# A change to a kernel

A Trainium2 kernel in Tile. Each change is traced through the code before it is run; then its result is given, and at the end why.

## The inputs

From the reference program:

~~~python
D_MODEL = 2048
BATCH = 1
SEQ = 256
DEPTH = 4
CHUNK = 64
Q_BLOCK = 128
N_MIXERS = 3
N_A = (DEPTH + 2) // 3
N_B = (DEPTH + 1) // 3
N_C = DEPTH // 3
PLE_DIM = 256
ROPE_THETA = 10000.0
EPS = 1e-6
DA_HEAD_DIM = 128
DA_V_DIM = 2 * DA_HEAD_DIM
DA_HEADS = D_MODEL // DA_V_DIM
DA_WIDTH = DA_HEADS * DA_V_DIM
MLA_NOPE = 128
MLA_ROPE = 64
MLA_V = 128
MLA_HEADS = D_MODEL // MLA_V
MLA_Q_RANK = 512
MLA_KV_RANK = 512
MLA_WIDTH = MLA_HEADS * MLA_V
LRU_WIDTH = D_MODEL
LRU_BLOCKS = 8
LRU_BLOCK = LRU_WIDTH // LRU_BLOCKS
CONV_WIDTH = 4
LRU_C = 8.0
F32 = jnp.float32
DEPTH_2 = 2
N_A_LAYERS = DEPTH_2 // 2
N_B_LAYERS = DEPTH_2 - N_A_LAYERS
SSD_EXPAND = 2
SSD_D_INNER = SSD_EXPAND * D_MODEL
SSD_HEAD_DIM = 64
SSD_N_HEADS = SSD_D_INNER // SSD_HEAD_DIM
SSD_N_GROUPS = 8
SSD_HEADS_PER_GROUP = SSD_N_HEADS // SSD_N_GROUPS
SSD_D_STATE = 128
SSD_CONV_W = 4
SSD_CHUNK = 256
SSD_BC_DIM = SSD_N_GROUPS * SSD_D_STATE
SSD_CONV_DIM = SSD_D_INNER + 2 * SSD_BC_DIM
def setup_inputs(seed=0):
    out = dict(first_inputs(seed))
    for name, value in second_inputs(seed + 1).items():
        if name != "x":
            out[name + "_2"] = value
    return out
def setup_inputs(seed=0):
    import zlib
    import numpy as np
    out = dict(_drawn_inputs(seed))
    spreads = {}
    factors = {'a_lambda_k1': 5.25,
     'a_lambda_q2': 3.025,
     'b_cq_norm': 8.0,
     'b_ckv_norm': 8.0,
     'b_q_nope_norm': 8.0,
     'b_q_rope_norm': 8.0,
     'b_k_nope_norm': 8.0,
     'b_k_rope_norm': 8.0,
     'c_b_a': 41.33,
     'c_b_x': 8.0,
     'ple_norm': 3.669,
     'ada_b_2': 8.0,
     'ln_g_2': 3.936,
     'ln_b_2': 4.018,
     'a_conv_b_2': 8.0,
     'a_D_2': 64.0,
     'a_norm_g_2': 26.151}
    for name, (base, spread) in spreads.items():
        noise = np.random.default_rng([zlib.crc32(name.encode()), seed]).standard_normal(out[name].shape)
        drawn = base * np.exp(spread * noise) if base else spread * noise
        out[name] = __import__('jax').numpy.asarray(drawn.astype(out[name].dtype))
    for name, factor in factors.items():
        out[name] = (out[name] * factor).astype(out[name].dtype)
    return out
~~~

## The kernel

This version passes the check below. Parts that the changes do not touch are left out, as marked.

~~~python
import math
from contextlib import ExitStack
import numpy as np
import concourse.bass as bass
import concourse.tile as tile
from concourse import mybir
from concourse.masks import make_identity
F32 = mybir.dt.float32
F32R = mybir.dt.float32r
I32 = mybir.dt.int32
BF16 = mybir.dt.bfloat16
AF = mybir.ActivationFunctionType
ALU = mybir.AluOpType
AX = mybir.AxisListType
P = 128
T = 256
D = 2048
EPS = 1e-6
EPS2 = 1e-5
ALPHA = 4.0 ** 0.25
BIG = 1e30
TWO_PI = 2.0 * math.pi
MAGIC = 12582912.0
WARM = 16
URGENT = 1000
_VEC_SPEC = [
# ... lines 27 to 32 left out
_VOFF = {}
_NV = 0
# ... lines 35 to 37 left out
_ROW_SPEC = [
# ... lines 39 to 41 left out
_ROFF = {}
_NR = 0
# ... lines 44 to 46 left out
_WEIGHTS = {
# ... lines 48 to 66 left out
def _cuts(name):
    return _WEIGHTS[name]
# ... lines 69 to 75 left out
        for k0 in range(0, kts, s):
# ... lines 77 to 83 left out
def _slopes():
    n = 24
    s = 2.0 ** (-8.0 * np.arange(1, n + 1) / n)
    return s.reshape(3, 8).astype(np.float32)
# ... lines 88 to 103 left out
    def f(a):
        return np.asarray(a)
    def cols(a):
        return f(a).reshape(-1, P).T
    vec = np.zeros((P, _NV), np.float32)
# ... lines 109 to 136 left out
    def __init__(self, gen, wait):
        self.gen, self.wait, self.done = gen, wait, False
    def step(self):
        try:
            self.wait = next(self.gen)
        except StopIteration:
            self.done = True
class Weight:
    def __init__(self, ap, name):
        self.ap, (self.kts, self.widths, self.step) = ap, _cuts(name)
    def part(self, n0, n, k0, k1):
        step = self.step or max(1, 2048 // n)
        c0 = k0 // step * step
        c1 = min(self.kts, c0 + step)
        assert k1 <= c1
        o = self.kts * P * n0 + c0 * P * n
        v = self.ap[o:o + (c1 - c0) * P * n].rearrange("(p k n) -> p k n", p=P, n=n)
        return v[:, k0 - c0:k1 - c0, :]
class Build:
    def __init__(self, ctx, tc, I, out):
        self.tc, self.nc, self.I, self.out = tc, tc.nc, I, out
        E = ctx.enter_context
        self.cp = E(tc.tile_pool(name="cp", bufs=1))
        self.sp = E(tc.tile_pool(name="sp", bufs=19))
        self.xp = E(tc.tile_pool(name="xp", bufs=4))
        self.wp = E(tc.tile_pool(name="wp", bufs=3))
        self.hp = E(tc.tile_pool(name="hp", bufs=3))
        self.tp = E(tc.tile_pool(name="tp", bufs=6))
        self.mp = E(tc.tile_pool(name="mp", bufs=4))
        self.rp = E(tc.tile_pool(name="rp", bufs=1))
        self.pa = E(tc.tile_pool(name="pa", bufs=2, space=bass.MemoryType.PSUM))
        self.pb = E(tc.tile_pool(name="pb", bufs=4, space=bass.MemoryType.PSUM))
        self.dp = E(tc.tile_pool(name="dp", bufs=1, space=bass.MemoryType.DRAM))
        self.phase = ExitStack()
        self.ap_ = self.phase.enter_context(tc.tile_pool(name="ada", bufs=1))
        self.jobs = []
        self.early = []
        self.late = False
        self.bg = []
# ... lines 176 to 179 left out
    def W(self, name, layer=0):
        return Weight(self.I[name][layer], name)
    def slot(self, dt=F32):
        return self.sp.tile([P, 4, T], dt, name="s", tag="s")
    def duo(self, x=False):
        if x:
            p = self.xp.tile([P, 4, 2, T], F32R, name="x", tag="x")
            return p[:, :, 0, :], p[:, :, 1, :], p
        return self.slot(F32R), self.slot(F32R)
    def tmp(self, n=512):
        t = self.tp.tile([P, 512], F32, name="t", tag="t")
        return t[:, :n]
    def small(self, shape):
        n = int(np.prod(shape[1:]))
        t = self.mp.tile([P, 16], F32, name="m", tag="m", bufs=32)
        v = t[:shape[0], :n]
        if len(shape) == 3:
            v = v.rearrange("p (a b) -> p a b", a=shape[1])
        return v
    def ps(self):
        return self.pb.tile([P, 512], F32, name="ps", tag="ps")
    def vec(self, name, i=0, n=1):
        o = _VOFF[name] + i
        return self.vecs[:, o:o + n]
    def row_load(self, dst, name, i, n, eng=None):
        o = _ROFF[name] + i
        (eng or self.nc.scalar).dma_start(out=dst, in_=self.I["row"][:, o:o + n].to_broadcast([P, n]))
    def go(self, gen, wait=0):
        j = Job(gen, wait)
        if wait <= 0:
            j.step()
        if not j.done:
            self.jobs.append(j)
        return j
    def ktick(self):
        for j in list(self.jobs):
            if j.done:
                continue
            j.wait -= 1
            if j.wait <= 0:
                j.step()
        self.jobs = [j for j in self.jobs if not j.done]
    def finish(self, *jobs):
        todo = [j for j in jobs if not j.done]
        while todo:
            for j in todo:
                j.step()
            todo = [j for j in todo if not j.done]
        self.jobs = [j for j in self.jobs if not j.done]
    def chunk_tick(self):
        self.bg_acc += self.bg_rate
        while self.bg and self.bg_acc >= 1.0:
            self.bg_acc -= 1.0
            self.bg.pop(0)()
    def load(self, src, kt, n):
        w = self.wp.tile([P, 4, 512], F32, name="w", tag="w")
        v = w[:, :, :].rearrange("p a b -> p (a b)")[:, :kt * n].rearrange("p (a b) -> p a b", a=kt)
        self.nc.sync.dma_start(out=v, in_=src)
        return v
    def split(self, w, kt, n):
        nc = self.nc
        parts = []
        half = max(1, min(kt, 1024 // n))
        for k0 in range(0, kt, half):
            k1 = min(kt, k0 + half)
            m = (k1 - k0) * n
            src = w[:, k0:k1, :].rearrange("p a b -> p (a b)")
            hi = self.hp.tile([P, 1024], F32R, name="hi", tag="hi")
            nc.scalar.activation(hi[:, :m], src, AF.Copy)
            lo = self.hp.tile([P, 1024], F32R, name="lo", tag="lo")
            nc.vector.tensor_tensor(out=lo[:, :m], in0=src, in1=hi[:, :m].bitcast(F32), op=ALU.subtract)
            for k in range(k1 - k0):
                parts.append((hi[:, k * n:(k + 1) * n], lo[:, k * n:(k + 1) * n]))
        return parts
    def chunks(self, W, kts, n0, n, merged=False):
        step = max(1, 2048 // n)
        cuts = list(range(0, kts, step)) + [kts]
        if len(self.early) == 4:
            cuts.insert(1, step // 2)
        for k0, k1 in zip(cuts[:-1], cuts[1:]):
            src = W.part(n0, n, k0, k1)
            with self.tc.high_priority(offset=self.ahead):
                if self.early:
                    self.early.pop(0)()
                w = self.load(src, k1 - k0, n)
                parts = self.split(w, k1 - k0, n)
            for k in range(k0, k1):
                yield k, parts[k - k0]
                if not merged or k % 2:
                    self.ktick()
            self.chunk_tick()
    def matB(self, W, kts, n0, n, x, outs):
        nt = (n + P - 1) // P
        for k, (hi, lo) in self.chunks(W, kts, n0, n):
            xh, xl = x(k)
            for i in range(nt):
                c0, c1 = i * P, min(n, (i + 1) * P)
                o, first, last = outs[i]
                for p, (a, b) in enumerate(((hi, xh), (hi, xl), (lo, xh))):
                    self.nc.tensor.matmul(
                        out=o, lhsT=a[:, c0:c1], rhs=b,
                        start=(k == 0 and p == 0 and first), stop=(k == kts - 1 and p == 2 and last))
    def accB(self):
        a = self.pa.tile([P, 2, 512], F32, name="acc", tag="acc")
        outs = [(a[:, i // 2, T * (i % 2):T * (i % 2) + T], i % 2 == 0, i % 2 == 1) for i in range(4)]
        return a, outs
    def groupB(self, W, kts, n0, x):
        a, outs = self.accB()
        self.matB(W, kts, n0, 512, x, outs)
        return a
    def matM(self, W, kts, n0, x):
        a = self.pa.tile([P, 2, 512], F32, name="acc", tag="acc")
        for k, (hi, lo) in self.chunks(W, kts, n0, 256, True):
            xh, _ = x(k)
            xx = x.pair(k)
            for i in range(2):
                c = slice(i * P, (i + 1) * P)
                self.nc.tensor.matmul(out=a[:, i, :], lhsT=hi[:, c], rhs=xx, start=(k == 0), stop=False)
                self.nc.tensor.matmul(out=a[:, i, :T], lhsT=lo[:, c], rhs=xh, start=False, stop=(k == kts - 1))
        return a
    def join(self, a, out):
        u = self.tmp().rearrange("p (a t) -> p a t", a=2)
        self.nc.scalar.activation(u, a[:, :, T:], AF.Copy)
        self.nc.vector.tensor_tensor(out=out, in0=a[:, :, :T], in1=u, op=ALU.add)
    def halves(self, W, kts, n0, x, out):
        for b in range(2):
            v = out[:, 2 * b:2 * b + 2, :]
            self.join(self.matM(W, kts, n0 + 256 * b, x), v)
            yield b, v
    def matA(self, W, kts, n0, n, x, outs=None):
        a = None
        if outs is None:
            a = self.pa.tile([P, 2, 512], F32, name="acc", tag="acc")
            outs = [a[:, t, :] for t in range(2)]
        for k, (hi, lo) in self.chunks(W, kts, n0, n):
            xh, xl = x(k)
            for t in range(2):
                s = slice(t * P, (t + 1) * P)
                for p, (b, w) in enumerate(((xh, hi), (xl, hi), (xh, lo))):
                    self.nc.tensor.matmul(
                        out=outs[t][:, :n], lhsT=b[:, s], rhs=w,
                        start=(k == 0 and p == 0), stop=(k == kts - 1 and p == 2))
        return a
    @staticmethod
    def xsel(slots, make=None):
        def f(k):
            j = k // 4
            if slots[j] is None:
                slots[j] = make(j)
            return slots[j][0][:, k % 4, :], slots[j][1][:, k % 4, :]
        f.pair = lambda k: slots[k // 4][2][:, k % 4].rearrange("p a t -> p (a t)")
        return f
    @staticmethod
    def four(a):
        return a.rearrange("p b (a t) -> p (b a) t", a=2)
    @staticmethod
    def flat(s):
        return s.rearrange("p a b -> p (a b)")
    def hilo(self, src, x=False):
        nc = self.nc
        d = self.duo(x)
        hi, lo = d[:2]
        nc.scalar.activation(hi, src, AF.Copy)
        nc.vector.tensor_tensor(out=lo, in0=src, in1=hi.bitcast(F32), op=ALU.subtract)
        return d
    def hilo_scaled(self, src, gcol, x=False):
        nc = self.nc
        d = self.duo(x)
        hi, lo = d[:2]
        for i in range(4):
            nc.scalar.activation(hi[:, i, :], src[:, i, :], AF.Copy, scale=gcol(i))
            nc.vector.scalar_tensor_tensor(
                out=lo[:, i, :], in0=src[:, i, :], scalar=gcol(i), in1=hi[:, i, :].bitcast(F32),
                op0=ALU.mult, op1=ALU.subtract)
        return d
    def sumsq_add(self, acc, src):
        nc = self.nc
        sq = self.slot()
        nc.scalar.activation(sq, src, AF.Square)
        f = self.flat(sq)
        if acc is None:
            acc = self.rp.tile([P, 512], F32, name="ssacc", tag="ssacc", bufs=3)
            nc.gpsimd.tensor_tensor(out=acc, in0=f[:, :512], in1=f[:, 512:], op=ALU.add)
        else:
            nc.gpsimd.tensor_tensor(out=acc, in0=acc, in1=f[:, :512], op=ALU.add)
            nc.gpsimd.tensor_tensor(out=acc, in0=acc, in1=f[:, 512:], op=ALU.add)
        return acc
    def colsum(self, out, acc):
        nc = self.nc
        ps = self.ps()
        for b in range(4):
            nc.tensor.transpose(ps[:, b * P:(b + 1) * P], acc[:, b * P:(b + 1) * P], self.ident)
        nc.vector.tensor_reduce(
            out=out, in_=ps.rearrange("p (h t f) -> p t h f", h=2, t=2), axis=AX.XY, op=ALU.add)
    def rpow(self, out, in_):
        n = 1
        for d in in_.shape[1:]:
            n *= d
        h = self.mhalf[:in_.shape[0], :n]
        if len(in_.shape) == 3:
            h = h.rearrange("p (a b) -> p a b", a=in_.shape[1])
        self.nc.gpsimd.tensor_tensor(out=out, in0=in_, in1=h, op=ALU.pow)
    def rms_r(self, acc, dim, eps):
        m = self.small([P, 2])
        if len(acc.shape) == 3:
            q = self.small([P, 2, 2])
            self.nc.gpsimd.tensor_tensor(out=q, in0=acc[:, 0:2, :], in1=acc[:, 2:4, :], op=ALU.add)
            self.nc.gpsimd.tensor_tensor(out=m, in0=q[:, 0, :], in1=q[:, 1, :], op=ALU.add)
        else:
            self.colsum(m, acc)
        self.nc.gpsimd.tensor_scalar(out=m, in0=m, scalar1=1.0 / dim, scalar2=eps, op0=ALU.mult, op1=ALU.add)
        r = self.rp.tile([P, 2], F32, name="r", tag="r", bufs=6)
        self.rpow(r, m)
        return r
    def bcast_tok(self, r, ps=None):
        ps = self.ps()[:, :T] if ps is None else ps
        for t in range(2):
            self.nc.tensor.transpose(ps[:, t * P:(t + 1) * P], r[:, t:t + 1].to_broadcast([P, P]), self.ident)
        return ps
    def norm_job(self, acc, rb=True):
        st = {}
        def g():
            st["r"] = self.rms_r(acc(), D, EPS)
            if not rb:
                return
            yield 3
            b = self.rp.tile([P, T], F32, name="rb", tag="rb", bufs=2)
            self.nc.vector.tensor_copy(out=b, in_=self.bcast_tok(st["r"]))
            st["rb"] = b
        wait, self.norm_wait = self.norm_wait, 8
        return self.go(g(), wait), st
    def setup(self):
        nc, cp, I = self.nc, self.cp, self.I
        self.h = [cp.tile([P, 4, T], F32, name=f"h{j}") for j in range(4)]
        self.ones = cp.tile([P, P], F32, name="ones")
        with self.tc.high_priority(offset=10000):
            nc.vector.memset(self.ones, 1.0)
            warm = self.ps()
            for i in range(WARM):
                nc.tensor.matmul(out=warm[:, :P], lhsT=self.ones, rhs=self.ones, start=(i == 0), stop=(i == WARM - 1))
        self.vecs = cp.tile([P, _NV], F32, name="vecs")
        posi = cp.tile([P, 2], I32, name="posi")
        self.x0 = [self.slot() for _ in range(4)]
        def load_h(j):
            nc.sync.dma_start(out=self.x0[j], in_=I["xT"][:, 4 * j:4 * j + 4, :])
        def load_first():
            load_h(0)
            nc.scalar.dma_start(out=self.vecs[:, :64], in_=I["vec"][:, :64])
        def load_rest():
            load_h(3)
            nc.sync.dma_start(out=posi, in_=I["pos"])
            nc.sync.dma_start(out=self.vecs[:, 64:], in_=I["vec"][:, 64:])
            self.inv = self.tmp(96)
            self.row_load(self.inv, "inv", 0, 96, nc.sync)
        self.early = [load_first, lambda: load_h(1), lambda: load_h(2), load_rest]
        self.mhalf = cp.tile([P, 16], F32, name="mhalf")
        nc.vector.memset(self.mhalf, -0.5)
        self.ident = cp.tile([P, P], F32, name="ident")
        make_identity(nc, self.ident)
        self.mask = cp.tile([P, P], BF16, name="mask")
        nc.vector.memset(self.mask, 0.0)
        nc.vector.memset(self.mask[0:1, 0:64], -BIG)
        self.ones16 = cp.tile([P, 64], BF16, name="ones16")
        nc.vector.memset(self.ones16, 1.0)
        self.pos = cp.tile([P, 2], F32, name="posf")
        self.posi = posi
    def lambdas(self):
        nc = self.nc
        lr = self.flat(self.slot())
        self.row_load(lr, "a_lambda_q1", 0, 1024)
# ... lines 450 to 453 left out
        nc.vector.tensor_tensor(out=prv[:, 1], in0=v[:, 2], in1=v[:, 3], op=ALU.mult)
        s = self.small([P, 4])
        nc.vector.tensor_reduce(out=s, in_=pr.rearrange("p (a e) -> p a e", a=4), axis=AX.X, op=ALU.add)
        e = self.small([P, 4])
        nc.scalar.activation(e, s, AF.Exp)
        self.nlam = self.cp.tile([P, 2], F32, name="nlam")
# ... lines 460 to 464 left out
    def rope_base(self):
# ... lines 466 to 472 left out
        self.sin = self.cp.tile([P, 2, n], F32, name="sin")
        self.cos = self.cp.tile([P, 2, n], F32, name="cos")
# ... lines 475 to 477 left out
        for dst, off, add in ((self.sin, 0.0, 0.0), (self.cos, 0.25, math.pi / 2)):
# ... lines 479 to 486 left out
            if add:
                nc.vector.tensor_scalar(out=r, in0=r, scalar1=add, scalar2=None, op0=ALU.add)
            nc.vector.tensor_scalar(out=r, in0=r, scalar1=3.141592, scalar2=-3.141592, op0=ALU.min, op1=ALU.max)
            nc.scalar.activation(dst, r, AF.Sin)
    def rope_tab(self, space, g, off, half):
        nc = self.nc
        C = space[:, 0, :].rearrange("p (t a b) -> p t a b", t=2, a=2)
        S = space[:, 1, :].rearrange("p (t a b) -> p t a b", t=2, a=2)
        g = g.rearrange("p (a b) -> p a b", a=2)
        for t in range(2):
            for a in range(2):
                nc.gpsimd.tensor_tensor(out=C[:, t, a, :], in0=self.cos[:, t, off:off + half], in1=g[:, a, :], op=ALU.mult)
                nc.vector.scalar_tensor_tensor(
                    out=S[:, t, a, :], in0=self.sin[:, t, off:off + half], scalar=(-1.0 if a == 0 else 1.0),
                    in1=g[:, 1 - a, :], op0=ALU.mult, op1=ALU.mult)
        return C, S
    def rope_apply(self, out, x, C, S, t, nh, half):
        nc = self.nc
        c = C[:, t].unsqueeze(1).to_broadcast([P, nh, 2, half])
        u = self.tmp(nh * 2 * half).rearrange("p (h a b) -> p h a b", h=nh, a=2)
        nc.gpsimd.tensor_tensor(out=u, in0=x, in1=c, op=ALU.mult)
        for a in range(2):
            s = S[:, t, a, :].unsqueeze(1).to_broadcast([P, nh, half])
            nc.vector.tensor_tensor(out=out[:, :, a, :], in0=x[:, :, 1 - a, :], in1=s, op=ALU.mult)
        nc.vector.tensor_tensor(out=out, in0=out, in1=u, op=ALU.add)
    def head_r(self, ss, r2d, r, eps, shape):
        nc = self.nc
        t, n = shape
        a = self.small([P, t, n])
        nc.gpsimd.tensor_tensor(out=a, in0=ss, in1=r2d.unsqueeze(2).to_broadcast([P, t, n]), op=ALU.mult)
        nc.gpsimd.tensor_scalar(out=a, in0=a, scalar1=1.0, scalar2=eps, op0=ALU.mult, op1=ALU.add)
        b = self.small([P, t, n])
        self.rpow(b, a)
        o = self.small([P, t, n])
        nc.gpsimd.tensor_tensor(out=o, in0=b, in1=r.unsqueeze(2).to_broadcast([P, t, n]), op=ALU.mult)
        return o
    def r2d(self, r, dim):
        q = self.rp.tile([P, 2], F32, name="r2", tag="r", bufs=6)
        self.nc.gpsimd.tensor_tensor(out=q, in0=r, in1=r, op=ALU.mult)
        self.nc.gpsimd.tensor_scalar(out=q, in0=q, scalar1=1.0 / dim, scalar2=0.0, op0=ALU.mult, op1=ALU.add)
        return q
    def tok(self, j):
        return self.flat(self.h[j]).rearrange("p (t n) -> p t n", t=2)
    def turn(self, ht):
        out = []
        for b in range(2):
            pt = self.ps()
            for i in range(2):
                for t in range(2):
                    self.nc.tensor.transpose(
                        pt[:, i * T + t * P:i * T + (t + 1) * P],
                        ht[:, t, (2 * b + i) * P:(2 * b + i + 1) * P], self.ident)
            out.append(pt)
        return out
    def gates(self, W, n0, x, rb=None):
        v = self.slot()
        for b, t in self.halves(W, 16, n0, x, v):
            if rb is not None:
                self.nc.vector.tensor_tensor(
                    out=t, in0=t, in1=rb.unsqueeze(1).to_broadcast([P, 2, T]), op=ALU.mult)
            self.nc.scalar.activation(t, t, AF.Silu)
        return v
    def gated(self, v, o):
        nc = self.nc
        hi, lo = self.duo()
        for b in range(2):
            s = slice(2 * b, 2 * b + 2)
            nc.vector.tensor_tensor(out=v[:, s, :], in0=v[:, s, :], in1=o[:, s, :], op=ALU.mult)
            nc.scalar.activation(hi[:, s, :], v[:, s, :], AF.Copy)
            nc.vector.tensor_tensor(out=lo[:, s, :], in0=v[:, s, :], in1=hi[:, s, :].bitcast(F32), op=ALU.subtract)
        return hi, lo
    def prep_first(self, src, gname, goff):
        st = {"acc": None}
        def f(j):
            v = self.hilo_scaled(src[j], lambda i: self.vec(gname, goff + 4 * j + i), True)
            st["acc"] = self.sumsq_add(st["acc"], src[j])
            return v
        return f, lambda: st["acc"]
    def prep(self, gname, goff, x=False):
        nc = self.nc
        st, jobs, out = {}, {}, {}
        def g(j):
            if "ss" not in st:
                st["ss"] = self.rp.tile([P, 4, 2], F32, name="ss", tag="ss", bufs=2)
            ht = self.tok(j)
            for t in range(2):
                sq = self.tmp()
                nc.scalar.activation(sq, ht[:, t, :], AF.Square, accum_out=st["ss"][:, j, t:t + 1])
            yield 3
            pts = self.turn(ht)
            d = self.duo(x)
            hi, lo = d[:2]
            for i in range(4):
                pv, gv = pts[i // 2][:, T * (i % 2):T * (i % 2) + T], self.vec(gname, goff + 4 * j + i)
                nc.scalar.activation(hi[:, i, :], pv, AF.Copy, scale=gv)
                nc.vector.scalar_tensor_tensor(
                    out=lo[:, i, :], in0=pv, scalar=gv, in1=hi[:, i, :].bitcast(F32), op0=ALU.mult, op1=ALU.subtract)
            out[j] = d
        def f(j):
            jobs[j] = self.go(g(j))
        def make(j):
            self.finish(jobs[j])
            return out[j]
        return f, make, lambda: st["ss"]
    def prep_modulated(self, layer):
        nc = self.nc
        jobs, out = {}, {}
        def g(j):
            yield 3
            pts = self.turn(self.tok(j))
            d = self.duo(True)
            hi, lo = d[:2]
            for i in range(4):
# ... lines 600 to 604 left out
                nc.vector.tensor_scalar(out=t, in0=pv, scalar1=sc, scalar2=sh, op0=ALU.mult, op1=ALU.add)
                nc.scalar.activation(hi[:, i, :], t, AF.Copy)
                nc.vector.tensor_tensor(out=lo[:, i, :], in0=t, in1=hi[:, i, :].bitcast(F32), op=ALU.subtract)
            out[j] = d
        def f(j):
            jobs[j] = self.go(g(j))
        def make(j):
            self.finish(jobs[j])
            return out[j]
        return f, make
    def out_proj(self, W, kts, y, prep, make=None):
        self.bg_rate = 0.57
        for j in range(4):
            a = self.matA(W, kts, 512 * j, 512, self.xsel(y, make))
            h = self.flat(self.h[j])
            self.nc.vector.tensor_tensor(out=h, in0=h, in1=self.flat(a), op=ALU.add)
            prep(j)
    def ple(self, i, make, acc, nxt):
        nc = self.nc
        pr = self.slot()
        nc.scalar.dma_start(out=pr[:, 0:2, :], in_=self.I["pT"][i])
        ph = self.slot(F32R)
        nc.scalar.activation(ph[:, 0:2, :], pr[:, 0:2, :], AF.Copy)
        nc.vector.tensor_tensor(out=ph[:, 2:4, :], in0=pr[:, 0:2, :], in1=ph[:, 0:2, :].bitcast(F32), op=ALU.subtract)
        Wg, Wp = self.W("ple_w_gate", i), self.W("ple_w_proj", i)
# ... lines 630 to 647 left out
    def layer_a(self, layer, j, x, acc, prep):
        nc = self.nc
        W = self.W("a_w_in", j)
        li = 0.8 - 0.6 * math.exp(-0.3 * layer)
        scale = P ** -0.5
        st = {}
        nj, nst = self.norm_job(acc, rb=False)
        K, Q, V, SG, RQ, Y = {}, {}, {}, {}, {}, {}
        self.bg_rate = 0.45
        def tables():
            if "k" not in st:
# ... lines 659 to 666 left out
                gs = self.rp.tile([P, 2], F32, name="gs", tag="gs", bufs=2)
# ... lines 668 to 670 left out
        def turned(which, a, t):
            C, S = st[which]
            x4 = a[:, t, :].rearrange("p (h a b) -> p h a b", h=4, a=2)
            u, v = self.tmp(), self.tmp()
            u4 = u.rearrange("p (h a b) -> p h a b", h=4, a=2)
            v4 = v.rearrange("p (h a b) -> p h a b", h=4, a=2)
            nc.vector.tensor_tensor(out=u4, in0=x4, in1=C[:, t].unsqueeze(1).to_broadcast([P, 4, 2, 64]), op=ALU.mult)
            nc.vector.tensor_tensor(
                out=v4, in0=x4[:, :, ::-1, :], in1=S[:, t].unsqueeze(1).to_broadcast([P, 4, 2, 64]), op=ALU.mult)
            nc.vector.tensor_tensor(out=v, in0=v, in1=u, op=ALU.add)
            return v
        def qk(which, dst, g, a, wait):
# ... lines 683 to 689 left out
            if which == "q":
                rs = self.rp.tile([P, 2, 2, 4], F32, name="rq", tag="rq", bufs=3)
# ... lines 692 to 798 left out
            def value():
                a = self.matA(W, 16, 2 * D + 512 * g, 512, x)
                v = self.flat(self.slot()).rearrange("p (t n) -> p t n", t=2)
                for t in range(2):
                    nc.scalar.activation(v[:, t, :], a[:, t, :], AF.Copy, scale=nst["r"][:, t:t + 1])
                V[g] = v
            def gate():
                a = self.matA(W, 16, 3 * D + 512 * g, 512, x)
                v = self.flat(self.slot()).rearrange("p (t n) -> p t n", t=2)
                for t in range(2):
                    nc.scalar.activation(v[:, t, :], a[:, t, :], AF.Silu, scale=nst["r"][:, t:t + 1])
                SG[g] = v
# ... lines 811 to 814 left out
        def close(i):
            self.finish(*heads[i])
            return Y.pop(i)
        return self.out_proj(self.W("a_w_out", j), 16, [None] * 4, prep, close)
    def layer_b(self, layer, x, acc, prep):
        nc = self.nc
        W = self.W("b_w_in")
# ... lines 822 to 825 left out
        st = {}
        self.bg_rate = 0.0
        def tables():
            tabs = self.slot()
            gr = self.tmp(P)
            self.row_load(gr[:, :64], "b_k_rope_norm", 0, 64)
            self.row_load(gr[:, 64:], "b_q_rope_norm", 0, 64)
            st["k"] = self.rope_tab(tabs[:, 0:2, :P], gr[:, :64], 64, 32)
            st["q"] = self.rope_tab(tabs[:, 0:2, P:], gr[:, 64:], 64, 32)
            st["kpe"] = tabs[:, 3, :]
        def latent(n, gname, av):
# ... lines 837 to 846 left out
            keep = self.rp.tile([P, 2], F32, name="rl", tag="rl", bufs=2)
            nc.gpsimd.tensor_copy(out=keep, in_=rr.rearrange("p a b -> p (a b)"))
            lat[n][1] = keep
        def kpe(kp):
# ... lines 851 to 876 left out
            nc.scalar.activation(st["kpe"], kpp[:, :T], AF.Copy)
        def latents(n, gname):
            v = self.slot()
            for _ in self.halves(W, 16, 512 * n, x, v):
                pass
            return self.go(latent(n, gname, v))
# ... lines 883 to 891 left out
        def nope(a, rq, hw):
            o = []
            for t in range(2):
                qn = self.tmp(2 * P)
                nc.vector.tensor_tensor(
                    out=qn.rearrange("p (h e) -> p h e", h=2),
                    in0=a[:, t, :2 * hw].rearrange("p (h e) -> p h e", h=2)[:, :, :P],
                    in1=rq[:, t, :].unsqueeze(2).to_broadcast([P, 2, P]), op=ALU.mult)
                o.append(qn)
            return o
        def nope_T(qns, gname, dst, c0):
            pt = self.ps()
            for t in range(2):
                for h in range(2):
                    nc.tensor.transpose(
                        pt[:, h * T + t * P:h * T + (t + 1) * P], qns[t][:, h * P:(h + 1) * P], self.ident)
            nc.scalar.activation(self.flat(dst[:, c0:c0 + 2, :]), pt, AF.Copy, scale=self.vec(gname))
# ... lines 909 to 1019 left out
        def gate(q):
            a = self.ps()
            self.matB(W, 16, 1088 + 256 * q, 256, x, [(a[:, :T], True, False), (a[:, T:], False, True)])
            if q % 2 == 0:
                sg[q // 2] = self.slot()
            t = sg[q // 2][:, 2 * (q % 2):2 * (q % 2) + 2, :]
            nc.vector.tensor_tensor(
                out=t, in0=a.rearrange("p (a b) -> p a b", a=2), in1=nst["rb"].unsqueeze(1).to_broadcast([P, 2, T]), op=ALU.mult)
            nc.scalar.activation(t, t, AF.Silu)
        def close(j):
            self.finish(pairs[2 * j], pairs[2 * j + 1])
            hi, lo = self.slot(F32R), self.slot(F32R)
            o = oT.pop(j)
            for b in range(2):
                v = slice(2 * b, 2 * b + 2)
                nc.vector.tensor_tensor(out=o[:, v, :], in0=o[:, v, :], in1=sg[j][:, v, :], op=ALU.mult)
                nc.scalar.activation(hi[:, v, :], o[:, v, :], AF.Copy)
                nc.vector.tensor_tensor(out=lo[:, v, :], in0=o[:, v, :], in1=hi[:, v, :].bitcast(F32), op=ALU.subtract)
            return hi, lo
        def heads(m):
            u = self.go(uq(m, self.matA(Wuq, 4, 384 * m, 384, xq)))
            k = self.go(ukv(m, self.matA(Wukv, 4, 512 * m, 512, xkv)))
            pend[m] = (u, k)
            pairs[m] = self.go(pair(m), 11)
# ... lines 1044 to 1053 left out
    def softplus(self, out, x, neg, tmps):
# ... lines 1055 to 1068 left out
        nc.vector.scalar_tensor_tensor(out=out, in0=u, scalar=2.0, in1=z, op0=ALU.mult, op1=ALU.add)
    def conv4(self, dst, src, wname, nct, ct, bias):
        nc = self.nc
        nc.scalar.activation(dst, src, AF.Identity, bias=bias, scale=self.vec(wname, 3 * nct + ct))
        for s in (1, 2, 3):
            nc.vector.scalar_tensor_tensor(
                out=dst[:, s:], in0=src[:, :T - s], scalar=self.vec(wname, (3 - s) * nct + ct), in1=dst[:, s:],
                op0=ALU.mult, op1=ALU.add)
    def layer_c(self, layer, x, acc, prep):
        nc = self.nc
        W = self.W("c_w_in")
# ... lines 1080 to 1082 left out
        sp4 = self.rp.tile([P, 16], F32, name="sp4", tag="sp4")
        tm = self.tmp(64)
        self.softplus(sp4, self.vec("c_lambda", 0, 16), True, [tm[:, 0:16], tm[:, 16:32], tm[:, 32:48]])
        sp8 = self.rp.tile([P, 16], F32, name="sp8", tag="sp8")
        nc.vector.tensor_scalar(out=sp8, in0=sp4, scalar1=-8.0, scalar2=None, op0=ALU.mult)
        nc.vector.tensor_scalar(out=sp4, in0=sp4, scalar1=4.0, scalar2=None, op0=ALU.mult)
        XC, XCS, HS = {}, {}, {}
        self.bg_rate = 0.0
        def conv(g):
            xc = self.slot()
            u = self.slot()
            for b, v in self.halves(W, 16, 512 * g, x, u):
                self.finish(nj)
                nc.vector.tensor_tensor(
                    out=v, in0=v, in1=nst["rb"].unsqueeze(1).to_broadcast([P, 2, T]), op=ALU.mult)
                for i in (2 * b, 2 * b + 1):
                    ct = 4 * g + i
                    self.conv4(xc[:, i, :], u[:, i, :], "c_conv_w", 16, ct, self.vec("c_conv_b", ct))
            XC[g] = xc
            XCS[g] = self.hilo(xc)
        def recur(g):
            xh, xl = XCS[g]
            gates = []
            for Wz, bname in ((Wa, "c_b_a"), (Wx, "c_b_x")):
                qs = [self.ps(), self.ps()]
                w = self.wp.tile([P, 4, 512], F32, name="w", tag="w")
# ... lines 1109 to 1146 left out
        def xb(g):
            conv(g)
            rj[g] = self.go(recur(g), 15)
        def gate(g):
            v = self.gates(W, D + 512 * g, x, nst["rb"])
            self.finish(rj[g])
            y.append(self.gated(v, HS.pop(g)))
# ... lines 1154 to 1159 left out
    def ada_setup(self):
        nc = self.nc
        self.sc = self.cp.tile([P, 16], F32, name="siluc")
        nc.scalar.activation(self.sc, self.vec("c_2", 0, 16), AF.Silu)
        self.mod = self.cp.tile([P, 96], F32, name="mod")
        st = {}
        def total(layer, q, acc):
            yield 4
            ps = self.ps()
            for i in range(4):
                nc.tensor.transpose(ps[:, i * P:(i + 1) * P], acc[:, i * P:(i + 1) * P], self.ident)
            m = self.small([P, 4])
            nc.vector.tensor_reduce(out=m, in_=ps.rearrange("p (i k) -> p i k", i=4), axis=AX.X, op=ALU.add)
            o = 48 * layer + 4 * q
            nc.vector.scalar_tensor_tensor(
                out=self.mod[:, o:o + 4], in0=m, scalar=(1.0 if q >= 4 else 0.0), in1=self.vec("ada_b_2", o, 4),
                op0=ALU.add, op1=ALU.add)
        def piece(layer, q, k):
            def f():
                src = self.W("ada_w_2", layer).part(512 * q, 512, 2 * k, 2 * k + 2)
                if self.late:
                    w = self.flat(self.slot()).rearrange("p (a n) -> p a n", a=2)
                    nc.sync.dma_start(out=w, in_=src)
                else:
                    with self.tc.high_priority(offset=self.ahead):
                        w = self.ap_.tile([P, 2, 512], F32, name="aw", tag="aw")
                        nc.sync.dma_start(out=w, in_=src)
                if k == 0 and self.late:
                    st["acc"] = self.rp.tile([P, 512], F32, name="ssacc", tag="ssacc", bufs=3)
                elif k == 0:
                    st["acc"] = self.ap_.tile([P, 512], F32, name="aacc", tag="aacc", bufs=1)
                for i in range(2):
                    c = self.sc[:, 2 * k + i:2 * k + i + 1]
                    if k == 0 and i == 0:
                        nc.vector.tensor_scalar(out=st["acc"], in0=w[:, i, :], scalar1=c, scalar2=None, op0=ALU.mult)
                    else:
                        nc.vector.scalar_tensor_tensor(
                            out=st["acc"], in0=w[:, i, :], scalar=c, in1=st["acc"], op0=ALU.mult, op1=ALU.add)
                if k == 7:
                    st["job"] = self.go(total(layer, q, st["acc"]))
# ... lines 1200 to 1205 left out
    def flush_bg(self, left):
        while len(self.bg) > left:
            self.bg.pop(0)()
            if "job" in self.ada_st:
                self.finish(self.ada_st["job"])
        if "job" in self.ada_st:
            self.finish(self.ada_st["job"])
# ... lines 1213 to 1225 left out
    def ln_scale(self, wait):
        def g():
            for j in range(4):
                self.nc.gpsimd.tensor_scalar(
                    out=self.h[j], in0=self.h[j], scalar1=ALPHA, scalar2=0.0, op0=ALU.mult, op1=ALU.add)
                yield 4
        return self.go(g(), wait)
    def ln_group(self, j, acc, layer, st):
        nc = self.nc
        h = self.h[j]
        av = self.four(acc)
        if j == 0:
            st["shift"] = self.slot()
            st["s1"] = self.rp.tile([P, 512], F32, name="ssacc", tag="ssacc", bufs=3)
            st["s2"] = self.rp.tile([P, 512], F32, name="ssacc", tag="ssacc", bufs=3)
# ... lines 1241 to 1243 left out
        def add(i):
            g = self.mod[:, 48 * layer + 32 + 4 * j + i:48 * layer + 33 + 4 * j + i]
            nc.vector.scalar_tensor_tensor(
                out=h[:, i, :], in0=av[:, i, :], scalar=g, in1=h[:, i, :], op0=ALU.mult, op1=ALU.add)
        def square(b):
            sq = self.tmp()
            nc.scalar.activation(sq, self.flat(h[:, 2 * b:2 * b + 2, :]), AF.Square)
            return sq
        def squares():
            for b in range(2):
                hb = self.flat(h[:, 2 * b:2 * b + 2, :])
                sq = square(b)
                if j == 0 and b == 0:
                    nc.gpsimd.tensor_copy(out=s1, in_=hb)
                    nc.vector.tensor_copy(out=s2, in_=sq)
                else:
                    nc.gpsimd.tensor_tensor(out=s1, in0=s1, in1=hb, op=ALU.add)
                    nc.vector.tensor_tensor(out=s2, in0=s2, in1=sq, op=ALU.add)
        def total(ps, v, start, stop):
            nc.tensor.matmul(out=ps[:, :T], lhsT=self.ones, rhs=v, start=start, stop=stop)
        def first():
            f = self.flat(h)
            s = self.tmp()
# ... lines 1267 to 1279 left out
        def partial():
            yield 8
            st["ps1"], st["ps2"] = self.ps(), self.ps()
            for k in range(2):
                total(st["ps1"], s1[:, k * T:(k + 1) * T], k == 0, False)
                total(st["ps2"], s2[:, k * T:(k + 1) * T], k == 0, False)
# ... lines 1286 to 1304 left out
    def ln_stats(self, st, late):
# ... lines 1306 to 1321 left out
        rs = self.rp.tile([P, T], F32, name="rb", tag="rb", bufs=2)
        nc.scalar.activation(rs, rb, AF.Copy)
        mr = self.rp.tile([P, T], F32, name="rb", tag="rb", bufs=2)
        nc.gpsimd.tensor_tensor(out=mr, in0=mu, in1=rs, op=ALU.mult)
        return rb, rs, mr, mu, late
    def ln_gb(self, j, i, layer):
        n = 16 * layer + 4 * j + i
        return self.vec("ln_g_2", n), self.vec("ln_b_2", n)
    def center(self, j, mu):
        for i in range(4):
            h = self.h[j][:, i, :]
            self.nc.vector.tensor_tensor(out=h, in0=h, in1=mu, op=ALU.subtract)
# ... lines 1334 to 1370 left out
    def layer_s(self, x):
        nc = self.nc
        W = self.W("a_in_w_2")
# ... lines 1374 to 1379 left out
        scr = self.dp.tile([64, T], F32, name="scr")
        self.bg_rate = 0.0
        def steps(dp):
# ... lines 1383 to 1389 left out
            A = self.small([64, 1])
# ... lines 1391 to 1409 left out
        def conv_group(c0, ct0):
            d = self.slot()
            u = self.slot()
            for b, _ in self.halves(W, 16, c0, x, u):
                for i in (2 * b, 2 * b + 1):
                    self.conv4(d[:, i, :], u[:, i, :], "a_conv_w_2", 48, ct0 + i, self.vec("a_conv_b_2", ct0 + i))
                v = self.flat(d[:, 2 * b:2 * b + 2, :])
                nc.scalar.activation(v, v, AF.Silu)
            return d
        cbs = {}
        BC = {}
# ... lines 1421 to 1434 left out
        for q in range(2):
            BC["B", q] = conv_group(4096 + 4096 + 512 * q, 32 + 4 * q)
            BC["C", q] = conv_group(4096 + 5120 + 512 * q, 40 + 4 * q)
            cj.append(self.go(cb_job(q), 6))
        def ssd(g, xT):
            self.finish(sj, cj[g // 4])
            tok = self.flat(self.slot()).rearrange("p (t n) -> p t n", t=2)
# ... lines 1442 to 1508 left out
        def z_group(g):
            z = self.gates(W, 512 * g, x)
            self.finish(gj[g])
            zj[g] = self.go(z_job(g, z))
# ... lines 1513 to 1519 left out
        def y2(j):
            self.finish(zj[j])
            return self.hilo(ys.pop(j), x=(j < 4))
# ... lines 1523 to 1526 left out
        st = {}
        s1, s2 = (self.small([P, 2, 4]) for _ in range(2))
        nm0, p1, p2, tot, dm, v, r, nmr = (self.small([P, 2]) for _ in range(8))
        def row(j):
            ps = self.ps()
            for i in range(4):
                c = 48 * layer + 32 + 4 * j + i
                nc.tensor.transpose(ps[:, i * P:(i + 1) * P], self.mod[:, c:c + 1].to_broadcast([P, P]), self.ident)
            st["row"] = self.tmp()
            nc.scalar.activation(st["row"], ps, AF.Copy)
            yield 0
# ... lines 1538 to 1575 left out
    def layer_d(self, ln):
# ... lines 1577 to 1579 left out
        E = 128.0
# ... lines 1581 to 1584 left out
        dpool = self.phase.enter_context(self.tc.tile_pool(name="dilt", bufs=1))
        dt = dpool.tile([P, 3, 384], F32, name="dil")
# ... lines 1587 to 1589 left out
        def mk(j):
            if j == 0:
                with self.tc.high_priority(offset=URGENT):
                    self.finish(self.go(self.ln_turn(0, 0, *ln, ops)))
                for q in (1, 2, 3):
                    jobs[q] = self.go(self.ln_turn(q, 0, *ln, ops), 4 * q - 3)
            else:
                self.finish(jobs[j])
            return ops[j]
        x = self.xsel([None] * 4, mk)
        KT, V, QT = {}, {}, {}
        def featB(Wm, c0, xf):
            s = self.slot()
            for _ in self.halves(Wm, 16, c0, xf, s):
                pass
            return s
# ... lines 1606 to 1621 left out
        def head(h):
# ... lines 1623 to 1627 left out
            for d in range(3):
                sc = self.ps()
                q, k = QT[d, hf][:, c, :], KT[d, hf][:, c, :]
                nc.tensor.matmul(out=sc[:, 0:P], lhsT=q[:, 0:P], rhs=k[:, 0:P], start=True, stop=True)
                nc.tensor.matmul(out=sc[:, P:384], lhsT=q[:, P:T], rhs=k, start=True, stop=True)
                sl = float(slopes[d, h]) * math.sqrt(E)
                nc.vector.scalar_tensor_tensor(
                    out=e0[:, d, :], in0=dil[d][:, 0:P], scalar=sl, in1=sc[:, 0:P], op0=ALU.mult, op1=ALU.add)
                nc.vector.scalar_tensor_tensor(
                    out=e1[:, d, :], in0=dil[d][:, P:], scalar=sl, in1=sc[:, P:384], op0=ALU.mult, op1=ALU.add)
            mx, nm, sm, rs_ = (self.small([P, 2]) for _ in range(4))
            nc.vector.tensor_reduce(out=mx[:, 0:1], in_=s0, axis=AX.X, op=ALU.max)
            nc.vector.tensor_reduce(out=mx[:, 1:2], in_=s1[:, :768], axis=AX.X, op=ALU.max)
            nc.gpsimd.tensor_scalar(out=nm, in0=mx, scalar1=-scale, scalar2=0.0, op0=ALU.mult, op1=ALU.add)
            for t, v in ((0, s0), (1, s1[:, :768])):
                nc.scalar.activation(v, v, AF.Exp, bias=nm[:, t:t + 1], scale=scale, accum_out=sm[:, t:t + 1])
            nc.vector.reciprocal(rs_, sm)
            for t, v in ((0, s0), (1, s1[:, :768])):
# ... lines 1646 to 1648 left out
            for d in range(3):
# ... lines 1650 to 1653 left out
                wT = self.tmp(384)
                nc.scalar.activation(wT, pw[:, :384], AF.Copy)
                wts.append(wT)
            yield 3
# ... lines 1658 to 1668 left out
        for hf in range(2):
            for d in range(3):
                QT[d, hf] = featB(Wi, 1024 * d + 512 * hf, x2)
            heads[hf] = [self.go(head(4 * hf + i), 3 + i * (8 if hf == 0 else 5)) for i in range(4)]
        lj = self.ln_scale(2)
        y = []
        for g in range(2):
            v = self.gates(Wi, 3072 + 512 * g, x2)
            self.finish(*heads[g])
            y.append(self.gated(v, oT.pop(g)))
        self.finish(lj)
        st = {}
        for j in range(4):
            self.ln_group(j, self.groupB(Wo, 8, 512 * j, self.xsel(y)), 1, st)
        r = self.ln_stats(st, 3)
        for j in range(4):
            self.ln_apply(j, 1, r)
            nc.sync.dma_start(out=self.out[:, 4 * j:4 * j + 4, :], in_=self.h[j])
def build(tc, I, out, stages="0123SD"):
    with ExitStack() as ctx:
        b = Build(ctx, tc, I, out)
        b.setup()
        prelude = [b.rope_base, b.lambdas, b.ada_setup]
        ln = None
        prep, acc = b.prep_first(b.x0, "norm_gain", 0)
        def run():
            for f in prelude:
                f()
                yield 2
            for j in range(4):
                tc.nc.scalar.dma_start(out=b.tok(j), in_=I["xt"][j])
                yield 2
        def make(j, prep=prep):
            if j == 0:
                b.go(run(), 16)
            return prep(j)
        for n, s in enumerate(stages):
            if s in "0123":
                i = int(s)
                x = b.xsel([None] * 4, make)
                pf, pmake, pacc = b.prep("ple_norm", 16 * i)
                layer = (b.layer_a, b.layer_b, b.layer_c)[i % 3]
                args = (i, i // 3, x, acc, pf) if i % 3 == 0 else (i, x, acc, pf)
                layer(*args)
                if i == 3:
                    mf, make = b.prep_modulated(0)
                    def nxt(j, mf=mf):
                        if j == 0:
                            b.flush_bg(96)
                        mf(j)
                else:
                    nxt, make, acc = b.prep("norm_gain", 16 * (i + 1), x=True)
                b.ple(i, pmake, pacc, nxt)
            elif s == "S":
                ln = b.layer_s(b.xsel([None] * 4, make))
            else:
                b.layer_d(ln)
        b.finish(*b.jobs)
        b.phase.close()
def kernel(**inputs):
# ... lines 1729 to 1732 left out
    I = {}
    feed = {}
    for name, a in arrays.items():
        feed[f"in_{name}_dram"] = a
        I[name] = nc.dram_tensor(f"in_{name}_dram", a.shape, mybir.dt.from_np(a.dtype), kind="ExternalInput").ap()
    out = nc.dram_tensor("out_0_dram", (P, 16, T), F32, kind="ExternalOutput").ap()
# ... lines 1739 to 1744 left out
~~~

## The check

Each version is built for the chip and then run in the instruction-level simulator with its race detector on. The run must end, and the outputs must be finite and agree with the reference within bounds. A version can fail by a data race, a semaphore race, a deadlock, NaN or inf, wrong values, a read of memory that it has not written, or a refusal by the build. The simulator fills memory that was never written with NaN and refuses most reads of bytes that still belong to an earlier tile. Tile gives a tile its slot at its first write; tiles of one tag take their slots in the order in which the code first writes them, while other ready work may be reordered; a deadlock over slots is found when the kernel is built.

## Change 1, to the kernel above

~~~diff
--- before.py
+++ after.py
@@ -236,10 +236,10 @@
         v = w[:, :, :].rearrange("p a b -> p (a b)")[:, :kt * n].rearrange("p (a b) -> p a b", a=kt)
         self.nc.sync.dma_start(out=v, in_=src)
         return v
-    def split(self, w, kt, n):
+    def split(self, w, kt, n, width=1024):
         nc = self.nc
         parts = []
-        half = max(1, min(kt, 1024 // n))
+        half = max(1, min(kt, width // n))
         for k0 in range(0, kt, half):
             k1 = min(kt, k0 + half)
             m = (k1 - k0) * n
@@ -254,7 +254,8 @@
     def chunks(self, W, kts, n0, n, merged=False):
         step = max(1, 2048 // n)
         cuts = list(range(0, kts, step)) + [kts]
-        if len(self.early) == 4:
+        first = len(self.early) == 5
+        if first:
             cuts.insert(1, step // 2)
         for k0, k1 in zip(cuts[:-1], cuts[1:]):
             src = W.part(n0, n, k0, k1)
@@ -262,7 +263,7 @@
                 if self.early:
                     self.early.pop(0)()
                 w = self.load(src, k1 - k0, n)
-                parts = self.split(w, k1 - k0, n)
+                parts = self.split(w, k1 - k0, n, 512 if first and k0 == 0 else 1024)
             for k in range(k0, k1):
                 yield k, parts[k - k0]
                 if not merged or k % 2:
@@ -415,23 +416,24 @@
         with self.tc.high_priority(offset=10000):
             nc.vector.memset(self.ones, 1.0)
             warm = self.ps()
+            nc.scalar.activation(self.small([P, 1]), self.ones[:, 0:1], AF.Copy)
             for i in range(WARM):
                 nc.tensor.matmul(out=warm[:, :P], lhsT=self.ones, rhs=self.ones, start=(i == 0), stop=(i == WARM - 1))
         self.vecs = cp.tile([P, _NV], F32, name="vecs")
         posi = cp.tile([P, 2], I32, name="posi")
         self.x0 = [self.slot() for _ in range(4)]
-        def load_h(j):
-            nc.sync.dma_start(out=self.x0[j], in_=I["xT"][:, 4 * j:4 * j + 4, :])
+        def load_x(j, i0=0, i1=4):
+            nc.sync.dma_start(out=self.x0[j][:, i0:i1, :], in_=I["xT"][:, 4 * j + i0:4 * j + i1, :])
         def load_first():
-            load_h(0)
+            load_x(0, 0, 2)
             nc.scalar.dma_start(out=self.vecs[:, :64], in_=I["vec"][:, :64])
         def load_rest():
-            load_h(3)
+            load_x(3)
             nc.sync.dma_start(out=posi, in_=I["pos"])
             nc.sync.dma_start(out=self.vecs[:, 64:], in_=I["vec"][:, 64:])
             self.inv = self.tmp(96)
             self.row_load(self.inv, "inv", 0, 96, nc.sync)
-        self.early = [load_first, lambda: load_h(1), lambda: load_h(2), load_rest]
+        self.early = [load_first, lambda: load_x(0, 2, 4), lambda: load_x(1), lambda: load_x(2), load_rest]
         self.mhalf = cp.tile([P, 16], F32, name="mhalf")
         nc.vector.memset(self.mhalf, -0.5)
         self.ident = cp.tile([P, P], F32, name="ident")
@@ -556,12 +558,18 @@
             nc.vector.tensor_tensor(out=lo[:, s, :], in0=v[:, s, :], in1=hi[:, s, :].bitcast(F32), op=ALU.subtract)
         return hi, lo
     def prep_first(self, src, gname, goff):
-        st = {"acc": None}
+        st = {}
         def f(j):
-            v = self.hilo_scaled(src[j], lambda i: self.vec(gname, goff + 4 * j + i), True)
-            st["acc"] = self.sumsq_add(st["acc"], src[j])
-            return v
-        return f, lambda: st["acc"]
+            return self.hilo_scaled(src[j], lambda i: self.vec(gname, goff + 4 * j + i), True)
+        def squares():
+            st["ss"] = self.rp.tile([P, 4, 2], F32, name="ss", tag="ss", bufs=2)
+            for j in range(4):
+                self.nc.sync.dma_start(out=self.tok(j), in_=self.I["xt"][j])
+            for j in range(4):
+                for t in range(2):
+                    sq = self.tmp()
+                    self.nc.scalar.activation(sq, self.tok(j)[:, t, :], AF.Square, accum_out=st["ss"][:, j, t:t + 1])
+        return f, squares, lambda: st["ss"]
     def prep(self, gname, goff, x=False):
         nc = self.nc
         st, jobs, out = {}, {}, {}
@@ -1688,19 +1696,17 @@
     with ExitStack() as ctx:
         b = Build(ctx, tc, I, out)
         b.setup()
-        prelude = [b.rope_base, b.lambdas, b.ada_setup]
+        prelude = [b.ada_setup, b.rope_base, b.lambdas]
         ln = None
-        prep, acc = b.prep_first(b.x0, "norm_gain", 0)
+        prep, squares, acc = b.prep_first(b.x0, "norm_gain", 0)
         def run():
+            squares()
+            yield 1
             for f in prelude:
                 f()
-                yield 2
-            for j in range(4):
-                tc.nc.scalar.dma_start(out=b.tok(j), in_=I["xt"][j])
-                yield 2
         def make(j, prep=prep):
             if j == 0:
-                b.go(run(), 16)
+                b.go(run(), 13)
             return prep(j)
         for n, s in enumerate(stages):
             if s in "0123":
~~~

### Trace

1. The hunks, in order.
 - `split` gains `width`: it sets how many k columns share one `hi`/`lo` tile (tags `hi`, `lo`).
 - `chunks`: the extra cut now keys on `len(self.early) == 5`. The first chunk splits with width 512.
 - `setup` adds a ScalarE activation into a `small` tile (tag `m`) from `ones`.
 - `load_h` becomes `load_x(j, i0, i1)`. `load_first` loads only `x0[0][:, 0:2, :]`. The `early` list has five entries, the second being `load_x(0, 2, 4)`.
 - `prep_first` loses `sumsq_add` and gains `squares()`, which loads `tok(j)` on the sync queue and accumulates squares into `ss` [P,4,2].
 - `build`: the prelude is reordered, `run` calls `squares()` first and starts at wait 13, and the later xt loads are gone.

2. `split` width. For the first chunk n = 512 (the width used by the printed `matA` calls of `layer_a`; the `qk` call is left out), so step = 4 and cuts = [0,4,8,12,16] become [0,2,4,8,12,16]. In chunk 0, kt = 2 and half = min(2, 512//512) = 1. k0 = 0 and 1 each take one `hi` and one `lo` tile with m = 512 of 1024 columns. Each `parts` entry slices [0:512], which was just written. Four chunk-0 tiles in two tags with 3 buffers each raise no slot conflict. Other chunks: half = 2, m = 1024, as before. `W.part(…,0,2)` has step 4, c0 = 0, c1 = 4, so the assert holds. This closes.

3. The new activation. `self.small([P, 1])` is SBUF, `self.ones` was memset before it in program order, and column 0 is within range. ScalarE may read and write SBUF. The result is never read, and the `m` tag has 32 buffers. Closes.

4. Which load precedes which read? Each chunk runs `self.early.pop(0)()` once, before its own weight load:
 - chunk 0 (k 0..1): `load_first`, writing `x0[0][:, 0:2, :]` and `vecs[:, :64]`.
 - chunk 1 (k 2..3): `load_x(0, 2, 4)`, writing `x0[0][:, 2:4, :]`.
 - chunk 2 (k 4..7): `load_x(1)`.
 - chunk 3 (k 8..11): `load_x(2)`.
 - chunk 4 (k 12..15): `load_rest`, with `load_x(3)`.
 For slots 1, 2 and 3 the first use is at k = 4, 8 and 12, after the pop of the same chunk. Those are in order.

5. Slot 0: is its second half written before it is read? `chunks` is a generator. Its first `yield k, parts[k - k0]` hands k = 0 to `matA`, which runs `xh, xl = x(k)`. In `xsel`, j = 0 and `slots[0] is None`, so `make(0)` runs, then `prep(0)`, then `hilo_scaled(src[0], …, True)`. That function has `for i in range(4):` with `nc.scalar.activation(hi[:, i, :], src[:, i, :], AF.Copy, scale=gcol(i))` and a VectorE `scalar_tensor_tensor` on the same `src[:, i, :]`. At i = 0 and 1 the bytes come from `load_first`. At i = 2 and 3 they are `x0[0][:, 2, :]` and `x0[0][:, 3, :]`, and the only statement that writes them is still in `self.early`; it is popped only when the generator resumes past k = 1.

6. Could scheduling rescue this? The second load is traced under `high_priority`, but dependencies follow the order in which the accesses are traced. With the read traced first and the DMA later, the edge is write-after-read: the DMA must wait for the ScalarE and VectorE reads. Priority cannot put it ahead of them. `self.x0[j]` comes from `self.slot()`, whose slot is granted at the first write, the half DMA. Bytes [2:4] × 256 × 4 = 2048 bytes per partition of that tile are then unwritten. `hilo_scaled` does not run again for slot 0, since `slots[j]` is cached, so nothing later corrects `hi`/`lo` for k = 2 and 3.

7. Is the first `chunks` user possibly something that does not pop at k = 0? The extra cut requires five entries, and the printed code pops only inside `chunks`. Whether the first user is `matA`, `matB` or `matM`, each calls `x(k)` right after the first yield, before the second pop. With another width the second pop is still later than k = 0. The suspicion stands.

8. `squares()` and the norm. `ss` is [P,4,2]; `rms_r` takes the three-dimensional branch, adding `acc[:, 0:2, :]` and `acc[:, 2:4, :]`, then q[0] and q[1], giving [P,2]. All 8 columns are written by `accum_out`. The layout matches `prep`. `tok(j)` is loaded before each read in trace order. The job created at k = 0 with wait 13 fires at the tick after k = 12. `norm_wait` is set in left-out `__init__` lines, so whether the norm job always follows `squares` cannot be settled here; the previous code also needed the k = 12 preparation first.

9. `self.inv` is a tag `t` tile written by `load_rest` at chunk 4, before k = 12. `squares` fires after k = 12 and takes eight `sq` tiles from the six buffers. `rope_base` reads `inv` later, so `inv` holds one slot. Each `sq` has one writer and no reader, and is released at once, leaving five slots to circulate from the free pool. No blockage follows.

10. `run` order: `ada_setup` reads `vec("c_2")`; the first 64 columns or the rest of `vecs` are both traced by chunk 4, before tick 13. The removed ScalarE xt loads are replaced by those in `squares`, before `out_proj` adds into `h`.

11. Ranking. The certain fault is step 5: at the first `x(0)` the kernel reads half of `x0[0]` before any instruction that writes it. It precedes every other open point and holds on every schedule. The bytes would be NaN-filled and feed the matmuls at k = 2 and 3, so NaN is the follow-on symptom, while the first failure expected is the read of memory never written.

Verdict before the run: it reads memory that it has not written, or goes out of bounds (chance of passing: 4 in 100).

### Result

The version read memory that it had not written, or went out of bounds.

~~~text
RuntimeError: Attempt to read data for sbuf tensor s_117 (id: 14) accessed memory that's uninitialized
~~~

## Trying a fix

Step 5 found it: `s_117` (id 14) is likely `x0[0]`, the `s`-tag tile whose columns 2 and 3 `hilo_scaled` reads before `load_x(0, 2, 4)`. A repair must convert those columns after that load and before k = 2; the load's own `early` entry does both.

~~~diff
--- before.py
+++ after.py
@@ -344,9 +344,10 @@
         nc.vector.tensor_tensor(out=lo, in0=src, in1=hi.bitcast(F32), op=ALU.subtract)
         return d
-    def hilo_scaled(self, src, gcol, x=False):
-        nc = self.nc
-        d = self.duo(x)
+    def hilo_scaled(self, src, gcol, x=False, d=None, span=range(4)):
+        nc = self.nc
+        if d is None:
+            d = self.duo(x)
         hi, lo = d[:2]
-        for i in range(4):
+        for i in span:
             nc.scalar.activation(hi[:, i, :], src[:, i, :], AF.Copy, scale=gcol(i))
             nc.vector.scalar_tensor_tensor(
@@ -561,5 +562,14 @@
         st = {}
         def f(j):
-            return self.hilo_scaled(src[j], lambda i: self.vec(gname, goff + 4 * j + i), True)
+            gcol = lambda i: self.vec(gname, goff + 4 * j + i)
+            if j > 0:
+                return self.hilo_scaled(src[j], gcol, True)
+            d = self.hilo_scaled(src[j], gcol, True, span=range(2))
+            load = self.early.pop(0)
+            def rest():
+                load()
+                self.hilo_scaled(src[j], gcol, True, d, range(2, 4))
+            self.early.insert(0, rest)
+            return d
         def squares():
             st["ss"] = self.rp.tile([P, 4, 2], F32, name="ss", tag="ss", bufs=2)
~~~

The matmuls of k = 0 and 1 need only columns 0 and 1 of the operand tile. The second pop now loads and converts columns 2 and 3 before k = 2 is yielded, into the cached tile, so no slot is added. The conversion is traced under high priority, but its DMA waits on no compute. The remaining risk is a fault hidden in the new `squares` order or its `t` tiles; passing looks likely. Chance of passing: 88 in 100.

The patched version passed the check.

The run confirms that the uninitialized read is gone and that `squares`, its order and its `t` tiles passed with it; the patched version was not run on a chip. The patch cures the fault and keeps the split load. It relies on `early[0]` being `load_x(0, 2, 4)` when `f(0)` runs; converting at the first use of k = 2 would be another place. Issuing both halves before the first yield would cure the read too. The narrower split and the prelude order were not tested alone.

## Why change 1 failed

The rule is that a read sees only writes traced before it; it comes from the order in which the code traces its accesses, which priority does not alter. Before the change `load_first` called `load_h(0)`, so all four columns of `x0[0]` had a writer before the first yield.

A chip would be harmed (not run): ScalarE and VectorE would split whatever SBUF held, and the matmuls at k = 2 and 3 would use garbage.

The trace in hindsight. The forecast was right, and by the true cause: step 5 decided it, with step 6 closing the priority escape. Step 2 took n = 512 for the first user, whose call stands in left-out lines; step 7 covered another width. Step 8 left open whether the norm job could run before `squares`, since `norm_wait` is set in left-out lines. The patched version keeps `squares` and its wait of 13, which settles that for the simulator, along with the `sq` and `inv` slots of step 9.

To carry over. When a load is cut into pieces handed out one per step of a generator, check that every piece of the tile is traced before the first yield whose consumer reads the whole tile, or cut the consumer in the same places, because priority cannot lift a later write over an earlier read.
